# A change to a kernel

A Trainium2 kernel in Tile for eight cores. Each change is traced through the code before it is run; then its result is given, and at the end why.

## The inputs

From the reference program:

~~~python
D_MODEL = 2048
BATCH = 1
SEQ = 256
DEPTH = 1
HEAD_DIM = 128
N_HEADS_TOTAL = D_MODEL // HEAD_DIM
N_HEADS_MOBA = N_HEADS_TOTAL // 2
N_HEADS_SB = N_HEADS_TOTAL - N_HEADS_MOBA
W_MOBA = N_HEADS_MOBA * HEAD_DIM
W_SB = N_HEADS_SB * HEAD_DIM
D_MIX = W_MOBA + W_SB
D_FF = -(-8 * D_MODEL // (3 * 256)) * 256
MOBA_BLOCK = 256
MOBA_TOPK = 3
MOBA_Q_CHUNK = 32
SB_Q_BLOCK = 128
ROPE_THETA = 500000.0
ROT_DIM = HEAD_DIM // 4
RMS_EPS = 1e-6
FFN_RES_SCALE = 0.5
kernel_name = "hybrid_moba_stickbreaking_macaron_block"
_drawn_inputs = setup_float32
def setup_float32(seed: int = 0) -> dict:
    key = jax.random.key(0)
    ks = jax.random.split(key, 20)
    def w(k, shape, fan_in):
        return jax.random.normal(k, shape, jnp.float32) * (fan_in ** -0.5)
    def gain(k, n):
        return 1.0 + 0.02 * jax.random.normal(k, (DEPTH, n), jnp.float32)
    return {
        "x": jax.random.normal(ks[0], (BATCH, SEQ, D_MODEL), jnp.float32),
        "ffn1_pre_g": gain(ks[1], D_MODEL),
        "ffn1_w_gate": w(ks[2], (DEPTH, D_MODEL, D_FF), D_MODEL),
        "ffn1_w_up": w(ks[3], (DEPTH, D_MODEL, D_FF), D_MODEL),
        "ffn1_w_down": w(ks[4], (DEPTH, D_FF, D_MODEL), D_FF),
        "ffn1_post_g": gain(ks[5], D_MODEL),
        "mix_pre_g": gain(ks[6], D_MODEL),
        "w_in": w(ks[7], (DEPTH, D_MODEL, 3 * D_MIX), D_MODEL),
        "moba_out_g": gain(ks[8], W_MOBA),
        "sb_out_g": gain(ks[9], W_SB),
        "w_out": w(ks[10], (DEPTH, D_MIX, D_MODEL), D_MIX),
        "mix_post_g": gain(ks[11], D_MODEL),
        "ffn2_pre_g": gain(ks[12], D_MODEL),
        "ffn2_w_gate": w(ks[13], (DEPTH, D_MODEL, D_FF), D_MODEL),
        "ffn2_w_up": w(ks[14], (DEPTH, D_MODEL, D_FF), D_MODEL),
        "ffn2_w_down": w(ks[15], (DEPTH, D_FF, D_MODEL), D_FF),
        "ffn2_post_g": gain(ks[16], D_MODEL),
    }
def setup_float32(seed=0):
    import zlib
    import numpy as np
    out = dict(_drawn_inputs(seed))
    spreads = {}
    factors = {'ffn1_pre_g': 3.313,
     'ffn1_post_g': 4.795,
     'mix_pre_g': 2.767,
     'moba_out_g': 24.58,
     'sb_out_g': 23.548,
     'mix_post_g': 11.931,
     'ffn2_pre_g': 20.59,
     'ffn2_post_g': 36.637}
    for name, (base, spread) in spreads.items():
        noise = np.random.default_rng([zlib.crc32(name.encode()), seed]).standard_normal(out[name].shape)
        drawn = base * np.exp(spread * noise) if base else spread * noise
        out[name] = __import__('jax').numpy.asarray(drawn.astype(out[name].dtype))
    for name, factor in factors.items():
        out[name] = (out[name] * factor).astype(out[name].dtype)
    return out
def setup_inputs():
    return {k: jnp.asarray(v).astype(jnp.bfloat16) for k, v in setup_float32(0).items()}
~~~

## The kernel

This version passes the check below.

~~~python
from contextlib import ExitStack
import numpy as np
from concourse import mybir
from concourse.masks import make_identity
import concourse.bass as bass
BF = mybir.dt.bfloat16
F32 = mybir.dt.float32
AF = mybir.ActivationFunctionType
ALU = mybir.AluOpType
AX = mybir.AxisListType
EPS = 1e-6
NEG = -1.0e30
def input_shard_spec():
    c = ("core_a", "core_b", "hbm")
    return {
        "ffn1_w_gate": (None, None, c),
        "ffn1_w_up": (None, None, c),
        "ffn1_w_down": (None, c, None),
        "ffn2_w_gate": (None, None, c),
        "ffn2_w_up": (None, None, c),
        "ffn2_w_down": (None, None, c),
        "w_out": (None, None, c),
        "ffn1_post_g": (None, c),
        "mix_post_g": (None, c),
        "ffn2_post_g": (None, c),
    }
def _tables():
    import ml_dtypes
    bf = ml_dtypes.bfloat16
    i = np.arange(128)
    tb = np.zeros((2, 128, 3, 128), np.float32)
    for ty in range(2):
        if ty == 0:
            mz = np.where(i[:, None] <= i[None, :], 0.0, NEG)
        else:
            mz = np.where(i[:, None] < i[None, :], 0.0, NEG)
            tb[ty, :, 2] = np.where(i[:, None] >= i[None, :], -1.0, 0.0)
        tb[ty, :, 0] = mz
        tb[ty, :, 1] = mz.T
    inv = 500000.0 ** (-np.arange(0, 32, 2, dtype=np.float32) / 32)
    ang = np.arange(256, dtype=np.float32)[:, None] * inv[None, :].astype(np.float32)
    cos, sin = np.cos(ang), np.sin(ang)
    rt = np.zeros((2, 128, 130), np.float32)
    for ty in range(2):
        cs, sn = (cos, sin) if ty == 0 else (np.ones_like(cos), np.zeros_like(sin))
        for h in range(2):
            sl = slice(h * 128, (h + 1) * 128)
            rt[ty, :, h * 64:(h + 1) * 64] = np.concatenate([cs[sl], cs[sl], -sn[sl], sn[sl]], axis=1)
        rt[ty, :, 128 + ty] = 1.0
    return tb.reshape(2, 128, 384).astype(bf), rt
GROUPS = [(256, 448), (0, 256)]
TILES = {2: (0, 0), 3: (0, 128), 4: (0, 256), 5: (0, 384), 0: (1, 0), 1: (1, 128)}
ORD = [(t, r) for t in (2, 3, 4) for r in range(8)] + [(5, r) for r in range(4)] + [(t, r) for t in (0, 1) for r in range(8)]
def kernel(tc, ins, outs):
    nc = tc.nc
    out = outs[0]
    x = ins["x"]
    RG = [list(range(8))]
    tbn, rtn = _tables()
    tb_d = nc.inline_tensor(tbn, name="tb_c")
    rt_d = nc.inline_tensor(rtn, name="rt_c")
    pid = nc.sync.partition_id()
    why = "the partition id is in range(8)"
    ty = nc.s_assert_within(pid >> 2, 0, 1, skip_runtime_bounds_check_because=why)
    hp = nc.s_assert_within(pid & 3, 0, 3, skip_runtime_bounds_check_because=why)
    base = nc.s_assert_within(pid * 256 + ty * 2048, 0, 3840, skip_runtime_bounds_check_because=why)
    sync_dep = mybir.DependencyInfo(mybir.DependencyClass.Sync, mybir.DependencyReason.DATA)
    E = mybir.EngineType
    with ExitStack() as st:
        sb = st.enter_context(tc.sbuf_pool(name="sb", bufs=1))
        wk = st.enter_context(tc.sbuf_pool(name="wk", bufs=2))
        w1 = st.enter_context(tc.sbuf_pool(name="w1", bufs=1))
        pm = st.enter_context(tc.psum_pool(name="pm", bufs=4))
        ps = st.enter_context(tc.psum_pool(name="ps", bufs=4))
        def smt(shape, dt=F32):
            return ps.tile(shape, dt, name="sm", tag="sm")
        def mmt(shape):
            return pm.tile(shape, F32, name="mm", tag="mm")
        a_all = [sb.tile([128, 8, 256], BF, name=f"a_all{t}") for t in range(5)]
        a_rem = sb.tile([64, 8, 256], BF, name="a_rem")
        xgd = [sb.tile([128, 8, 256], BF, name=f"xgd{h}") for h in range(2)]
        o_all = [a_all[0], a_all[1]]
        y_all = [a_all[2], a_all[3]]
        SN = ("y", "x1", "o", "w", "x2", "z")
        S = {(n, h): sb.tile([128, 128], F32, name=f"S{n}{h}") for n in SN for h in range(2)}
        ident = sb.tile([128, 128], BF, name="ident")
        make_identity(nc, ident[:])
        for t_ in S.values():
            nc.gpsimd.memset(t_[:], 0.0)
        cc = st.enter_context(tc.collective(
            replica_groups=RG, shared_outs=[t_[:] for t_ in a_all + [a_rem] + xgd + list(S.values())], sems=32))
        sems = iter(cc.sems)
        st.enter_context(tc.manual_schedule(engines={E.PE, E.Activation, E.DVE, E.Pool, E.SP}))
        m8 = sb.tile([128, 16, 256], BF, name="m8")
        xt = m8[:].rearrange("p (a r) f -> p a r f", a=2)
        xv = x[0].rearrange("(a p) (r f) -> p a r f", p=128, r=8)
        flight = []
        def load(o, i, kb, limit=1100):
            d = nc.sync.dma_start(out=o, in_=i)
            tot = 0
            for p, k in reversed(flight):
                tot += k
                if tot >= limit:
                    tc.add_manual_dep(d.ins, p.ins.name, sync_dep, reason="few loads in flight")
                    break
            flight.append((d, kb))
            return d
        G = sb.tile([128, 128], BF, name="G")
        nc.vector.memset(G[:], 0.0)
        G2 = sb.tile([128, 128], BF, name="G2")
        nc.vector.memset(G2[:], 0.0)
        sel = sb.tile([128, 2, 128], F32, name="sel")
        nc.vector.memset(sel[:], 0.0)
        nc.vector.memset(sel[0:8, 1], 1.0 / 1024)
        nc.vector.memset(sel[0:4, 1], 0.0)
        nc.vector.memset(sel[0:4, 0], 1.0 / 1024)
        nc.scalar.dma_start(out=G[0:16, :], in_=ins["ffn1_pre_g"][0].rearrange("(c p) -> c p", p=128))
        for o, n, nm in ((32, 2, "ffn1_post_g"), (64, 2, "mix_post_g")):
            nc.gpsimd.dma_start(out=G[o:o + n, :], in_=ins[nm][0].rearrange("(c p) -> c p", p=128))
        g2row = sb.tile([128, 256], BF, name="g2row")
        nc.gpsimd.dma_start(out=g2row[:], in_=ins["ffn2_post_g"][0:1, :].broadcast_to([128, 256]))
        nc.scalar.preload_act_table_set("natural_log_exp_and_others")
        identF_ = sb.tile([128, 128], F32, name="identF")
        identF = identF_[:]
        nc.vector.tensor_copy(identF, ident[:])
        onesF = sb.tile([128, 128], F32, name="onesF")
        nc.vector.memset(onesF[:], 1.0)
        onesB = sb.tile([128, 128], BF, name="onesB")
        nc.vector.memset(onesB[:], 1.0)
        c1 = sb.tile([128, 128], F32, name="c1")
        nc.vector.memset(c1[:], 4.0 / 2048)
        c2 = sb.tile([128, 128], F32, name="c2")
        nc.vector.memset(c2[:], 1.0 / 2048)
        epsc = sb.tile([128, 2], F32, name="epsc")
        nc.vector.memset(epsc[:, 0:1], EPS)
        nc.vector.memset(epsc[:, 1:2], 4 * EPS)
        def rsqrt(o, i, n, k=0, scale=1.0):
            l = w1.tile([128, 256], F32, name="lnt")
            nc.scalar.activation(l[:, 0:n], i, AF.Ln, scale=scale, bias=epsc[:, k:k + 1])
            nc.scalar.activation(o, l[:, 0:n], AF.Exp, scale=-0.5)
        def ag(d, a, pat="R p f -> S p R f", how="repeat"):
            s = next(sems)
            inc = cc.remote_dma_broadcast_einops(d, a, remote_sem=s, **{how: pat})
            cc.wait_inc(s, inc, acquire=[d])
        def ag_row(key, row):
            ag(S[key][0:8, :], row[:], "R p f -> S (R p) f")
        def mm(o, l, r, start, stop):
            nc.tensor.matmul(o, l, r, start=start, stop=stop, skip_group_check=True)
        rem_copies = {1: [], 2: []}
        xo_tok = sb.tile([128, 2, 256], BF, name="xo_tok")
        tb = sb.tile([128, 3, 128], BF, name="tb")
        rt = sb.tile([128, 130], F32, name="rt")
        def load_small():
            load(xo_tok[:], x[0].rearrange("(a p) f -> p a f", p=128)[:, :, bass.ds(pid * 256, 256)], 128, 9999)
            for o, nm in ((34, "mix_pre_g"), (66, "ffn2_pre_g")):
                load(G[o:o + 2, :], ins[nm][0, bass.ds(pid * 256, 256)].rearrange("(c p) -> c p", p=128), 1, 9999)
            for j, nm in enumerate(("moba_out_g", "sb_out_g")):
                load(G[36 + 2 * j:38 + 2 * j, :], ins[nm][0, bass.ds(hp * 256, 256)].rearrange("(c p) -> c p", p=128), 1, 9999)
            load(tb[:], tb_d[bass.ds(ty, 1), :, :].rearrange("o p (a b) -> p (o a) b", a=3), 96, 9999)
            load(rt[:], rt_d[bass.ds(ty, 1), :, :].rearrange("o p a -> p (o a)"), 65, 9999)
        def load_gu(f):
            W = {}
            for g, (c0, wid) in enumerate(GROUPS):
                for kp in range(4):
                    w = sb.tile([128, 4, 2, wid], BF, tag=f"w{g}{kp}", name=f"w{f}{g}{kp}")
                    if f == 1 and g == 0:
                        load(xt[:, :, 2 * kp:2 * kp + 2], xv[:, :, 2 * kp:2 * kp + 2], 256, 9999)
                    for j, nm in enumerate(("gate", "up")):
                        src = ins[f"ffn{f}_w_{nm}"][0].rearrange("(k p) f -> p k f", p=128)
                        if f == 1:
                            load(w[:, :, j, :], src[:, 4 * kp:4 * kp + 4, c0:c0 + wid], wid, 9999)
                        else:
                            n = 2 if g == 0 else 4
                            for k in range(0, 4, n):
                                load(w[:, k:k + n, j, :], src[:, 4 * kp + k:4 * kp + k + n, c0:c0 + wid], wid * n // 4, 430)
                    W[g, kp] = w
                    if f == 1 and g == 0 and kp == 2:
                        load_small()
                    if g == 0:
                        wr = sb.tile([128, 4, 2, 64], BF, tag=f"wr{kp}", name=f"wr{f}{kp}")
                        rem_copies[f].append((wr, w))
                        W[5, kp] = wr
            return W
        def copy_rem(f, kp):
            wr, w = rem_copies[f][kp]
            nc.vector.tensor_copy(wr[:, :, 0, :], w[:, :, 0, 384:448])
            nc.gpsimd.tensor_copy(wr[:, :, 1, :], w[:, :, 1, 384:448])
        def load_down1():
            src = ins["ffn1_w_down"][0]
            D = {}
            for t in (2, 3, 4, 5, 0, 1):
                n = 64 if t == 5 else 128
                w = sb.tile([128, 2048], BF, tag=f"wd{t}", name=f"wd1{t}")
                if t == 5:
                    nc.gpsimd.memset(w[64:128, :], 0.0)
                load(w[0:n], src[t * 128 if t < 5 else 640:(t * 128 if t < 5 else 640) + n, :], 4 * n)
                D[t] = w
            return D
        def load_down2():
            src = ins["ffn2_w_down"][0].rearrange("(r q) f -> r q f", r=8)
            D = {}
            for t in (2, 3, 4, 5, 0, 1):
                if t == 5:
                    w = sb.tile([128, 4, 256], BF, tag="wd5", name="wd25")
                    rem = src[:, 640:704, :].rearrange("(i two) p f -> two p i f", two=2)
                    for two in range(2):
                        load(w[64 * two:64 * two + 64], rem[two], 128)
                else:
                    w = sb.tile([128, 8, 256], BF, tag=f"wd{t}", name=f"wd2{t}")
                    load(w[:], src[:, t * 128:t * 128 + 128, :].rearrange("r p f -> p r f"), 512)
                D[t] = w
            return D
        W1 = load_gu(1)
        g1 = sb.tile([128, 16], F32, name="g1")
        xg = [sb.tile([128, 4, 256], BF, name=f"xg{i}") for i in range(4)]
        ss0 = sb.tile([128, 2, 4], F32, name="ss0")
        def x_piece(i):
            tp = smt([128, 4, 256], BF)
            for c in range(4):
                for h in range(2):
                    nc.tensor.transpose(tp[:, c, h * 128:(h + 1) * 128],
                                        xt[:, h, 2 * i + c // 2, (c % 2) * 128:(c % 2) * 128 + 128], ident[:])
            if i == 0:
                gps = smt([128, 128], BF)
                nc.tensor.transpose(gps[:, 0:16], G[0:16, :], ident[0:16, 0:16])
                nc.vector.tensor_copy(g1[:], gps[:, 0:16])
            nc.vector.tensor_tensor(out=xg[i][:, 0:3], in0=tp[:, 0:3],
                                    in1=g1[:, 4 * i:4 * i + 3].unsqueeze(2).broadcast_to([128, 3, 256]), op=ALU.mult)
            nc.scalar.activation(xg[i][:, 3, :], tp[:, 3, :], AF.Copy, scale=g1[:, 4 * i + 3:4 * i + 4])
            copy_rem(1, i)
            for h in range(2):
                jk = w1.tile([128, 2, 256], BF, name="jk0")
                nc.scalar.activation(jk[:], xt[:, h, 2 * i:2 * i + 2], AF.Square, accum_out=ss0[:, h, i:i + 1])
        def gu_mm(W, bank, t, c, j, rhs, sl, start, stop):
            g, off = TILES[t]
            if t == 5:
                mm(bank[:, 0, sl], W[5, c // 4][:, c % 4, :, :].rearrange("p a b -> p (a b)"), rhs, start, stop)
            else:
                mm(bank[:, j, sl], W[g, c // 4][:, c % 4, j, off:off + 128], rhs, start, stop)
        def gu_evac(bank, t, R, send=True):
            n = 64 if t == 5 else 128
            gs = wk.tile([128, 256], F32, name="gs", tag="yg")
            us = wk.tile([128, 256], F32, name="us", tag="yn")
            e = wk.tile([128, 256], F32, name="e", tag="xn")
            a = sb.tile([128, 256], BF, name="a_send", tag=f"a_send{t}")
            nc.vector.tensor_tensor(out=gs[:n], in0=bank[:n, 0, :], in1=R[:n], op=ALU.mult)
            nc.scalar.activation(e[:n], gs[:n], AF.Silu)
            if t == 5:
                nc.vector.tensor_tensor(out=us[:n], in0=bank[64:128, 0, :], in1=R[64:128], op=ALU.mult)
            else:
                nc.vector.tensor_tensor(out=us[:n], in0=bank[:, 1, :], in1=R[:], op=ALU.mult)
            nc.vector.tensor_tensor(out=a[:n], in0=us[:n], in1=e[:n], op=ALU.mult)
            if not send:
                if t == 5:
                    nc.gpsimd.memset(a[64:128], 0.0)
            elif t == 5:
                ag(a_rem[:], a[:64])
            else:
                ag(a_all[t][:], a[:])
            return a
        def pack_rem(f):
            ar = sb.tile([128, 4, 256], BF, tag="ar", name=f"ar{f}")
            v = a_rem[:].rearrange("p (i two) f -> two p i f", two=2)
            for two in range(2):
                nc.vector.tensor_copy(ar[64 * two:64 * two + 64], v[two])
            return ar
        R0 = sb.tile([128, 256], F32, name="R0")
        banks = {t: mmt([128, 2, 256]) for t in (2, 3, 4, 5)}
        full = slice(0, 256)
        def g0(c):
            rhs = xg[c // 4][:, c % 4, :]
            for j in range(2):
                for t in (2, 3, 4):
                    gu_mm(W1, banks[t], t, c, j, rhs, full, c == 0 and j == 0, c == 15)
            gu_mm(W1, banks[5], 5, c, 0, rhs, full, c == 0, c == 15)
        x_piece(0)
        for i in range(4):
            g0(4 * i)
            g0(4 * i + 1)
            if i < 3:
                x_piece(i + 1)
            else:
                break
            g0(4 * i + 2)
            g0(4 * i + 3)
        gps = smt([128, 128], BF)
        nc.tensor.transpose(gps[:], G[:], ident[:])
        gT = sb.tile([128, 128], F32, name="gT")
        nc.vector.tensor_copy(gT[:], gps[:])
        gp1, gm, gpm, g2 = gT[:, 32:34], gT[:, 34:36], gT[:, 64:66], gT[:, 66:68]
        xo = [sb.tile([128, 2, 128], F32, name=f"xo{h}") for h in range(2)]
        tp = smt([128, 2, 2, 128], BF)
        for h in range(2):
            for j in range(2):
                nc.tensor.transpose(tp[:, h, j, :], xo_tok[:, h, j * 128:(j + 1) * 128], ident[:])
            nc.vector.tensor_copy(xo[h][:], tp[:, h])
        colM, colS = rt[:, 128:129], rt[:, 129:130]
        gout = sb.tile([128, 2], F32, name="gout")
        nc.vector.tensor_scalar(gout[:], gT[:, 36:38], colM, None, op0=ALU.mult)
        nc.vector.scalar_tensor_tensor(out=gout[:], in0=gT[:, 38:40], scalar=colS, in1=gout[:], op0=ALU.mult, op1=ALU.add)
        flags = sb.tile([128, 2, 128], BF, name="flags")
        nc.vector.tensor_scalar(flags[:, 0], onesB[:], colM, None, op0=ALU.mult)
        nc.vector.tensor_scalar(flags[:, 1], onesB[:], colS, -1.0, op0=ALU.mult, op1=ALU.mult)
        rope = rt[:, 0:128].rearrange("p (h f) -> p h f", h=2)
        MBz = tb[:, 0:1, :].broadcast_to([128, 2, 128])
        MBq, nTri, nOne, fOne = tb[:, 1, :], tb[:, 2, :], flags[:, 1], flags[:, 0]
        g0(14)
        g0(15)
        ssum = sb.tile([128, 2], F32, name="ssum")
        rs0 = sb.tile([128, 2], F32, name="rs0")
        nc.vector.tensor_reduce(out=ssum[:], in_=ss0[:], axis=AX.X, op=ALU.add)
        rsqrt(rs0[:], ssum[:], 2, 0, 1.0 / 2048)
        nc.scalar.preload_act_table_set("silu_and_others")
        dg = sb.tile([128, 2, 128], F32, name="dg")
        for h in range(2):
            nc.vector.tensor_scalar(dg[:, h, :], identF, rs0[:, h:h + 1], None, op0=ALU.mult)
        rp = smt([128, 256])
        mm(rp[:], onesF[:], dg[:].rearrange("p a b -> p (a b)"), True, True)
        nc.vector.tensor_copy(R0[:], rp[:])
        D1 = load_down1()
        wv = ins["w_in"][0].rearrange("(k p) f -> p k f", p=128)
        win = []
        for kp in range(4):
            w = sb.tile([128, 4, 3, 256], BF, name=f"win{kp}")
            for s_ in range(3):
                load(w[:, :, s_, :], wv[:, 4 * kp:4 * kp + 4, bass.ds(base + s_ * 1024, 256)], 256)
            win.append(w)
        for j in range(4):
            load(m8[:, 4 * j:4 * j + 4], ins["w_out"][0].rearrange("(k p) f -> p k f", p=128)[:, 4 * j:4 * j + 4], 256, 430)
        wo = m8
        acts = {}
        for t in (2, 3, 4, 5):
            acts[t] = gu_evac(banks[t], t, R0, False)
        def g1_tile(t):
            b = smt([128, 2, 256])
            for j in range(2):
                for c in range(16):
                    gu_mm(W1, b, t, c, j, xg[c // 4][:, c % 4, :], full, c == 0, c == 15)
            acts[t] = gu_evac(b, t, R0, False)
        g1_tile(0)
        g1_tile(1)
        def col(g, n=128):
            return g.unsqueeze(2).broadcast_to([128, 2, n])
        def row_step(key, sq):
            p = smt([128, 128])
            for ft in range(2):
                mm(p[:], onesB[:], sq[:, ft, :], ft == 0, ft == 1)
            row = sb.tile([1, 128], F32, tag=f"row{key[1]}", name="row")
            nc.scalar.activation(row[:], p[0:1, :], AF.Copy)
            ag_row(key, row)
        def sum_chain(h, *args):
            y = smt([128, 2, 128])
            for r in range(8):
                mm(y[:].rearrange("p a b -> p (a b)"), ident[:], y_all[h][:, r, :], r == 0, r == 7)
            yield from norm_chain(h, y[:], *args)
        def norm_chain(h, y, n1, n2, gain, gnext, cst, k):
            sq = wk.tile([128, 2, 128], BF, name="sqs", tag="sqs")
            yg = wk.tile([128, 2, 128], F32, name="yg", tag="yg")
            yn = wk.tile([128, 2, 128], F32, name="yn", tag="yn")
            xn = wk.tile([128, 2, 128], F32, name="xn", tag="xn")
            nc.scalar.activation(sq[:], y, AF.Square)
            nc.vector.tensor_tensor(out=yg[:], in0=y, in1=col(gain), op=ALU.mult)
            nc.vector.tensor_tensor(out=yn[:], in0=yg[:], in1=col(gnext), op=ALU.mult)
            nc.vector.tensor_tensor(out=xn[:], in0=xo[h][:], in1=col(gnext), op=ALU.mult)
            yield
            row_step((n1, h), sq)
            yield
            p = smt([128, 128])
            mm(p[:], cst[:], S[n1, h][:], True, True)
            R = wk.tile([128, 128], F32, name="Rn")
            rsqrt(R[:], p[:], 128, k)
            Rb = R[:].unsqueeze(1).broadcast_to([128, 2, 128])
            xs = sb.tile([128, 2, 128], BF, tag=f"xs{h}", name=f"xs{n1}{h}")
            nc.vector.tensor_tensor(out=yn[:], in0=yn[:], in1=Rb, op=ALU.mult)
            nc.vector.tensor_tensor(out=xs[:], in0=yn[:], in1=xn[:], op=ALU.add)
            ag(xgd[h][:], xs[:].rearrange("p a b -> p (a b)"))
            nc.vector.tensor_tensor(out=yg[:], in0=yg[:], in1=Rb, op=ALU.mult)
            nc.vector.tensor_tensor(out=xo[h][:], in0=xo[h][:], in1=yg[:], op=ALU.add)
            sq2 = wk.tile([128, 2, 128], BF, name="sqs", tag="sqs")
            nc.scalar.activation(sq2[:], xo[h][:], AF.Square)
            yield
            row_step((n2, h), sq2)
        def run(gen, at):
            n = 0
            for n, _ in enumerate(gen):
                for c in at.get(n, ()):
                    next(c, None)
        def down1(h):
            yp = sb.tile([128, 2048], BF, tag=f"w1{h}", name=f"yp{h}")
            for b in range(4):
                y = mmt([128, 4, 128])
                for n, t in enumerate((2, 3, 4, 5, 0, 1)):
                    for c in range(4):
                        mm(y[:, c, :], D1[t][:, (4 * b + c) * 128:(4 * b + c + 1) * 128],
                           acts[t][:, h * 128:(h + 1) * 128], n == 0 and c == 0, n == 5)
                    yield
                o, i = yp[:, b * 512:(b + 1) * 512], y[:].rearrange("p a b -> p (a b)")
                if b % 2 == 0:
                    nc.vector.tensor_copy(o, i)
                else:
                    nc.scalar.activation(o, i, AF.Copy)
            ag(y_all[h][:], yp[:], "R p (S f) -> S p R f", "rearrange")
        run(down1(0), {})
        nc.scalar.preload_act_table_set("natural_log_exp_and_others")
        cA = sum_chain(0, "y", "x1", gp1, gm, c1, 1)
        run(down1(1), {11: [cA], 15: [cA]})
        next(cA)
        cB = sum_chain(1, "y", "x1", gp1, gm, c1, 1)
        W2 = load_gu(2)
        qkT = [sb.tile([128, 4, 128], BF, name=f"qkT{h}") for h in range(2)]
        vs = [sb.tile([128, 256], BF, name=f"vs{h}") for h in range(2)]
        rs1 = [sb.tile([128, 2], F32, name=f"rs1{h}") for h in range(2)]
        def qkv(h, qk, v):
            for part in range(2):
                for c in range(16):
                    lhs = xgd[h][:].rearrange("p r (a b) -> p (r a) b", a=2)[:, c, :]
                    w = win[c // 4]
                    if part == 0:
                        mm(qk[:].rearrange("p a b -> p (a b)"), lhs, w[:, c % 4, 0:2, :].rearrange("p a b -> p (a b)"), c == 0, c == 15)
                    else:
                        mm(v[:], lhs, w[:, c % 4, 2, :], c == 0, c == 15)
                    yield
        def attn_chain(h, qk, v):
            r = rs1[h]
            sp_ = smt([128, 1])
            mm(sp_[:], S["x1", h][:], c2[:, 0:1], True, True)
            rsqrt(r[:, 0:1], sp_[:], 1)
            nc.vector.tensor_scalar(r[:, 1:2], r[:, 0:1], 128.0 ** -0.25, None, op0=ALU.mult)
            yield
            b = w1.tile([128, 4, 128], BF, name="qkb")
            t1 = w1.tile([128, 4, 32], F32, name="t1")
            t2 = w1.tile([128, 4, 32], F32, name="t2")
            nc.scalar.activation(b[:], qk[:], AF.Copy, scale=r[:, 1:2])
            nc.vector.tensor_tensor(out=t1[:], in0=b[:, :, 0:32], in1=rope[:, h:h + 1, 0:32].broadcast_to([128, 4, 32]), op=ALU.mult)
            nc.vector.tensor_tensor(out=t2[:, :, 0:16], in0=b[:, :, 16:32], in1=rope[:, h:h + 1, 32:48].broadcast_to([128, 4, 16]), op=ALU.mult)
            nc.vector.tensor_tensor(out=t2[:, :, 16:32], in0=b[:, :, 0:16], in1=rope[:, h:h + 1, 48:64].broadcast_to([128, 4, 16]), op=ALU.mult)
            nc.vector.tensor_tensor(out=b[:, :, 0:32], in0=t1[:], in1=t2[:], op=ALU.add)
            yield
            tp = smt([128, 4, 128], BF)
            for j in range(4):
                nc.tensor.transpose(tp[:, j, :], b[:, j, :], ident[:])
            nc.vector.tensor_copy(qkT[h][:], tp[:])
            yield
            nk = h + 1
            Q = qkT[h]
            Z = smt([128, nk, 256])
            for kt in range(nk):
                for hd in range(2):
                    mm(Z[:, kt, hd * 128:(hd + 1) * 128], qkT[kt][:, 2 + hd, :], Q[:, hd, :], kt == 0 and hd == 0, False)
            mm(Z[:, h, :].rearrange("p (a b) -> p a b", a=2), ident[:], MBz, False, True)
            Sc = smt([128, 2, nk * 128])
            for hd in range(2):
                for kt in range(nk):
                    mm(Sc[:, hd, kt * 128:(kt + 1) * 128], Q[:, hd, :], qkT[kt][:, 2 + hd, :], hd == 0 and kt == 0, False)
                mm(Sc[:, hd, h * 128:(h + 1) * 128], ident[:], MBq, False, True)
            e = wk.tile([128, nk, 256], F32, name="zab", tag="zab")
            nc.scalar.activation(e[:], Z[:], AF.Abs)
            nc.scalar.activation(e[:], e[:], AF.Exp, scale=-1.0)
            nc.scalar.activation(e[:], e[:], AF.Ln, bias=1.0)
            m = wk.tile([128, 2], F32, name="mx")
            nc.vector.tensor_reduce(out=m[:], in_=Sc[:], axis=AX.X, op=ALU.max)
            dm = wk.tile([128, 2, 128], BF, name="dm")
            for hd in range(2):
                nc.vector.tensor_scalar(dm[:, hd, :], ident[:], m[:, hd:hd + 1], -1.0, op0=ALU.mult, op1=ALU.mult)
            sp = w1.tile([128, nk, 256], F32, name="spl", tag="spl")
            s1 = w1.tile([128, nk, 256], BF, name="sph", tag="sph")
            s2 = w1.tile([128, nk, 256], BF, name="spw", tag="spw")
            nc.vector.scalar_tensor_tensor(out=sp[:], in0=Z[:], scalar=0.0, in1=e[:], op0=ALU.max, op1=ALU.add)
            nc.vector.tensor_copy(s1[:], sp[:])
            nc.vector.tensor_tensor(out=s2[:], in0=sp[:], in1=s1[:], op=ALU.subtract)
            yield
            nc.scalar.activation(vs[h][:], v[:], AF.Copy, scale=r[:, 0:1])
            for kt in range(nk):
                mm(Z[:, kt, :], fOne, dm[:].rearrange("p a b -> p (a b)"), False, False)
                for n, s_ in enumerate((s1, s2)):
                    mm(Z[:, kt, :], nTri, s_[:, kt, :], False, kt == h and n == 1)
                    if kt < h:
                        mm(Z[:, kt, :], nOne, s_[:, h, :], False, n == 1)
            aT = w1.tile([128, nk, 256], BF, name="aT", tag="aT")
            nc.scalar.activation(aT[:], Z[:], AF.Exp)
            yield
            D = smt([128, 256])
            for kt in range(nk):
                mm(D[:], fOne, aT[:, kt, :], kt == 0, kt == h)
            O = smt([128, 2, 128])
            for hd in range(2):
                for kt in range(nk):
                    mm(O[:, hd, :], vs[kt][:, hd * 128:(hd + 1) * 128], aT[:, kt, hd * 128:(hd + 1) * 128], kt == 0, kt == h)
            rd = wk.tile([128, 256], F32, name="rd", tag="rd")
            nc.scalar.activation(rd[:], D[:], AF.Ln, bias=colS)
            nc.scalar.activation(rd[:], rd[:], AF.Exp, scale=-1.0)
            og = sb.tile([128, 2, 128], BF, name=f"og{h}")
            for hd in range(2):
                nc.vector.scalar_tensor_tensor(out=og[:, hd], in0=O[:, hd], scalar=gout[:, hd:hd + 1],
                                               in1=rd[:, hd * 128:(hd + 1) * 128], op0=ALU.mult, op1=ALU.mult)
            ag(o_all[h][:], og[:].rearrange("p a b -> p (a b)"))
            o = w1.tile([128, 2, 128], F32, name="ob")
            osq = wk.tile([128, 2, 128], BF, name="sqs", tag="sqs")
            nc.vector.tensor_tensor(out=o[:], in0=O[:], in1=rd[:].rearrange("p (a b) -> p a b", a=2), op=ALU.mult)
            nc.scalar.activation(osq[:], o[:], AF.Square)
            yield
            row_step(("o", h), osq)
        def w_out(h, P):
            for ft in range(2):
                for g in range(2):
                    for n in range(8):
                        c = g * 8 + n
                        mm(P[:, g, ft, :], wo[:, c, ft * 128:(ft + 1) * 128],
                           o_all[h][:, c // 2, (c % 2) * 128:(c % 2) * 128 + 128], n == 0, n == 7)
            rp_ = smt([128, 2, 128])
            for g in range(2):
                mm(rp_[:, g, :], sel[:, g, :], S["o", h][:], True, True)
            R = wk.tile([128, 2, 128], F32, name="Rab", tag="rd")
            rsqrt(R[:].rearrange("p a b -> p (a b)"), rp_[:].rearrange("p a b -> p (a b)"), 256)
            w = wk.tile([128, 2, 2, 128], F32, name="zab", tag="zab")
            nc.vector.tensor_tensor(out=w[:], in0=P[:], in1=R[:].unsqueeze(2).broadcast_to([128, 2, 2, 128]), op=ALU.mult)
            nc.vector.tensor_tensor(out=w[:, 0], in0=w[:, 0], in1=w[:, 1], op=ALU.add)
            return w[:, 0]
        qkA, vA = mmt([128, 4, 128]), mmt([128, 256])
        tA = attn_chain(0, qkA, vA)
        run(qkv(0, qkA, vA), {0: [cA], 2: [cB], 4: [cB], 8: [cB], 12: [tA], 15: [tA], 20: [cB], 27: [tA], 31: [tA]})
        qkB, vB = mmt([128, 4, 128]), mmt([128, 256])
        tB = attn_chain(1, qkB, vB)
        run(qkv(1, qkB, vB), {7: [tA], 9: [tB, tA], 13: [tA], 15: [tB], 28: [tB], 31: [tB]})
        PA = mmt([128, 2, 2, 128])
        wA = w_out(0, PA)
        cA = norm_chain(0, wA, "w", "x2", gpm, g2, c2, 0)
        next(tB)
        next(cA)
        next(cA)
        next(tB)
        next(cA)
        next(tB, None)
        for kp in range(4):
            copy_rem(2, kp)
        next(cA, None)
        wB = w_out(1, mmt([128, 2, 2, 128]))
        cB = norm_chain(1, wB, "w", "x2", gpm, g2, c2, 0)
        next(cB)
        R2 = sb.tile([128, 256], F32, name="R2")
        def norm2(h):
            p = smt([128, 128])
            mm(p[:], c2[:], S["x2", h][:], True, True)
            rsqrt(R2[:, h * 128:(h + 1) * 128], p[:], 128)
        def gu_half(bank, t, h):
            for j in range(1 if t == 5 else 2):
                for c in range(16):
                    rhs = xgd[h][:].rearrange("p r (a b) -> p (r a) b", a=2)[:, c, :]
                    gu_mm(W2, bank, t, c, j, rhs, slice(h * 128, h * 128 + 128), c == 0, c == 15)
                    yield
        FIRST = (2, 3, 4, 5)
        banks = {t: mmt([128, 2, 256]) for t in FIRST}
        run(gu_half(banks[2], 2, 0), {3: [cB], 20: [cB]})
        run(gu_half(banks[3], 3, 0), {20: [cB]})
        norm2(0)
        for t in FIRST[2:]:
            run(gu_half(banks[t], t, 0), {})
        xh = sb.tile([128, 2, 2, 128], BF, name="xh")
        for h in range(2):
            nc.vector.tensor_copy(xh[:, h], xo[h][:])
        run(gu_half(banks[2], 2, 1), {})
        norm2(1)
        nc.scalar.preload_act_table_set("silu_and_others")
        for t in FIRST:
            if t != 2:
                run(gu_half(banks[t], t, 1), {})
            gu_evac(banks[t], t, R2)
        D2 = load_down2()
        for t in (0, 1):
            b = smt([128, 2, 256])
            for h in range(2):
                run(gu_half(b, t, h), {})
            gu_evac(b, t, R2)
            if t == 0:
                ar2 = pack_rem(2)
                tp = smt([128, 2, 256], BF)
                for h in range(2):
                    for j in range(2):
                        nc.tensor.transpose(tp[:, h, j * 128:(j + 1) * 128], xh[:, h, j, :], ident[:])
                x2t = sb.tile([128, 2, 256], F32, name="x2t")
                nc.vector.tensor_copy(x2t[:], tp[:])
        nc.scalar.preload_act_table_set("natural_log_exp_and_others")
        def down_tok(h, z):
            for n, (t, r) in enumerate(ORD):
                src = ar2 if t == 5 else a_all[t]
                mm(z[:], src[:, r, h * 128:(h + 1) * 128], D2[t][:, r, :], n == 0, n == 43)
                yield
        def out_chain(h, z):
            zf = wk.tile([128, 1], F32, name="zf")
            jk = w1.tile([128, 256], BF, name="jk")
            zg = w1.tile([128, 256], F32, name="zg")
            nc.scalar.activation(jk[:], z[:], AF.Square, accum_out=zf[:])
            nc.vector.tensor_tensor(out=zg[:], in0=z[:], in1=g2row[:], op=ALU.mult)
            yield
            p = smt([128, 128])
            mm(p[:], zf[:].broadcast_to([128, 128]), identF, True, True)
            row = sb.tile([1, 128], F32, tag=f"row{h}", name="row")
            nc.scalar.activation(row[:], p[0:1, :], AF.Copy)
            ag_row(("z", h), row)
            yield
            p = smt([128, 1])
            mm(p[:], S["z", h][:], c1[:, 0:1], True, True)
            s = wk.tile([128, 1], F32, name="fs")
            rsqrt(s[:], p[:], 1, 1)
            fo = sb.tile([128, 256], BF, name=f"fo{h}")
            nc.vector.scalar_tensor_tensor(out=fo[:], in0=zg[:], scalar=s[:], in1=x2t[:, h, :], op0=ALU.mult, op1=ALU.add)
            ag(xgd[h][:], fo[:])
            nc.sync.dma_start(out=out[0, h * 128:(h + 1) * 128, :].rearrange("p (r f) -> p r f", r=8), in_=xgd[h][:])
        z0, z1 = mmt([128, 256]), mmt([128, 256])
        run(down_tok(0, z0), {})
        cA = out_chain(0, z0)
        next(cA)
        run(down_tok(1, z1), {7: [cA], 25: [cA]})
        next(cA, None)
        cB = out_chain(1, z1)
        for _ in range(3):
            next(cB, None)
        next(cB, None)
~~~

## The check

Each version is built for the chip and then run in the instruction-level simulator with its race detector on. The run must end, and the outputs must be finite and agree with the reference within bounds. A version can fail by a data race, a semaphore race, a deadlock, NaN or inf, wrong values, a read of memory that it has not written, or a refusal by the build. The simulator fills memory that was never written with NaN and refuses most reads of bytes that still belong to an earlier tile. Tile gives a tile its slot at its first write; tiles of one tag take their slots in the order in which the code first writes them, while other ready work may be reordered; a deadlock over slots is found when the kernel is built.

## Change 1, to the kernel above

~~~diff
--- before.py
+++ after.py
@@ -204,10 +204,11 @@
                     w = sb.tile([128, 4, 256], BF, tag="wd5", name="wd25")
                     rem = src[:, 640:704, :].rearrange("(i two) p f -> two p i f", two=2)
                     for two in range(2):
-                        load(w[64 * two:64 * two + 64], rem[two], 128)
+                        load(w[64 * two:64 * two + 64], rem[two], 128, 300)
                 else:
                     w = sb.tile([128, 8, 256], BF, tag=f"wd{t}", name=f"wd2{t}")
-                    load(w[:], src[:, t * 128:t * 128 + 128, :].rearrange("r p f -> p r f"), 512)
+                    for r in (0, 4):
+                        load(w[:, r:r + 4], src[r:r + 4, t * 128:t * 128 + 128, :].rearrange("r p f -> p r f"), 256, 300)
                 D[t] = w
             return D
         W1 = load_gu(1)
@@ -323,7 +324,7 @@
         for kp in range(4):
             w = sb.tile([128, 4, 3, 256], BF, name=f"win{kp}")
             for s_ in range(3):
-                load(w[:, :, s_, :], wv[:, 4 * kp:4 * kp + 4, bass.ds(base + s_ * 1024, 256)], 256)
+                load(w[:, :, s_, :], wv[:, 4 * kp:4 * kp + 4, bass.ds(base + s_ * 1024, 256)], 256, 430)
             win.append(w)
         for j in range(4):
             load(m8[:, 4 * j:4 * j + 4], ins["w_out"][0].rearrange("(k p) f -> p k f", p=128)[:, 4 * j:4 * j + 4], 256, 430)
@@ -331,14 +332,23 @@
         acts = {}
         for t in (2, 3, 4, 5):
             acts[t] = gu_evac(banks[t], t, R0, False)
-        def g1_tile(t):
-            b = smt([128, 2, 256])
+        for t in (0, 1):
+            acts[t] = sb.tile([128, 256], BF, name="a_send", tag=f"a_send{t}")
+        def g1_half(t, h):
+            b = smt([128, 2, 128])
+            sl = slice(h * 128, h * 128 + 128)
             for j in range(2):
                 for c in range(16):
-                    gu_mm(W1, b, t, c, j, xg[c // 4][:, c % 4, :], full, c == 0, c == 15)
-            acts[t] = gu_evac(b, t, R0, False)
-        g1_tile(0)
-        g1_tile(1)
+                    gu_mm(W1, b, t, c, j, xg[c // 4][:, c % 4, sl], slice(0, 128), c == 0, c == 15)
+            gs = wk.tile([128, 128], F32, name="gs", tag="yg")
+            us = wk.tile([128, 128], F32, name="us", tag="yn")
+            e = wk.tile([128, 128], F32, name="e", tag="xn")
+            nc.vector.tensor_tensor(out=gs[:], in0=b[:, 0], in1=R0[:, sl], op=ALU.mult)
+            nc.scalar.activation(e[:], gs[:], AF.Silu)
+            nc.vector.tensor_tensor(out=us[:], in0=b[:, 1], in1=R0[:, sl], op=ALU.mult)
+            nc.vector.tensor_tensor(out=acts[t][:, sl], in0=us[:], in1=e[:], op=ALU.mult)
+        for t in (0, 1):
+            g1_half(t, 0)
         def col(g, n=128):
             return g.unsqueeze(2).broadcast_to([128, 2, n])
         def row_step(key, sq):
@@ -386,25 +396,36 @@
                 for c in at.get(n, ()):
                     next(c, None)
         def down1(h):
-            yp = sb.tile([128, 2048], BF, tag=f"w1{h}", name=f"yp{h}")
-            for b in range(4):
-                y = mmt([128, 4, 128])
-                for n, t in enumerate((2, 3, 4, 5, 0, 1)):
-                    for c in range(4):
-                        mm(y[:, c, :], D1[t][:, (4 * b + c) * 128:(4 * b + c + 1) * 128],
-                           acts[t][:, h * 128:(h + 1) * 128], n == 0 and c == 0, n == 5)
-                    yield
-                o, i = yp[:, b * 512:(b + 1) * 512], y[:].rearrange("p a b -> p (a b)")
+            yp = sb.tile([128, 2048], BF, tag=f"w0{h}", name=f"yp{h}")
+            y = [mmt([128, 4, 128]) for _ in range(4)]
+            def prod(n, t, b):
+                for c in range(4):
+                    mm(y[b][:, c, :], D1[t][:, (4 * b + c) * 128:(4 * b + c + 1) * 128],
+                       acts[t][:, h * 128:(h + 1) * 128], n == 0 and c == 0, n == 5)
+            def evac(b):
+                o, i = yp[:, b * 512:(b + 1) * 512], y[b][:].rearrange("p a b -> p (a b)")
                 if b % 2 == 0:
                     nc.vector.tensor_copy(o, i)
                 else:
                     nc.scalar.activation(o, i, AF.Copy)
+            seq = list(enumerate((2, 3, 4, 5, 0, 1)))
+            if h == 0:
+                order = [(n, t, b) for n, t in seq[:4] for b in range(4)] + [(n, t, b) for b in range(4) for n, t in seq[4:]]
+            else:
+                order = [(n, t, b) for b in range(4) for n, t in seq]
+            for n, t, b in order:
+                prod(n, t, b)
+                yield
+                if n == 5:
+                    evac(b)
             ag(y_all[h][:], yp[:], "R p (S f) -> S p R f", "rearrange")
         run(down1(0), {})
+        for t in (0, 1):
+            g1_half(t, 1)
         nc.scalar.preload_act_table_set("natural_log_exp_and_others")
         cA = sum_chain(0, "y", "x1", gp1, gm, c1, 1)
-        run(down1(1), {11: [cA], 15: [cA]})
         next(cA)
+        run(down1(1), {4: [cA], 13: [cA], 21: [cA]})
         cB = sum_chain(1, "y", "x1", gp1, gm, c1, 1)
         W2 = load_gu(2)
         qkT = [sb.tile([128, 4, 128], BF, name=f"qkT{h}") for h in range(2)]
@@ -518,10 +539,10 @@
             return w[:, 0]
         qkA, vA = mmt([128, 4, 128]), mmt([128, 256])
         tA = attn_chain(0, qkA, vA)
-        run(qkv(0, qkA, vA), {0: [cA], 2: [cB], 4: [cB], 8: [cB], 12: [tA], 15: [tA], 20: [cB], 27: [tA], 31: [tA]})
+        run(qkv(0, qkA, vA), {5: [tA], 9: [cB], 14: [cB], 15: [tA], 26: [cB], 31: [tA]})
         qkB, vB = mmt([128, 4, 128]), mmt([128, 256])
         tB = attn_chain(1, qkB, vB)
-        run(qkv(1, qkB, vB), {7: [tA], 9: [tB, tA], 13: [tA], 15: [tB], 28: [tB], 31: [tB]})
+        run(qkv(1, qkB, vB), {0: [cB], 3: [tA], 9: [tB, tA], 13: [tA], 15: [tB], 20: [tA], 28: [tB], 31: [tB]})
         PA = mmt([128, 2, 2, 128])
         wA = w_out(0, PA)
         cA = norm_chain(0, wA, "w", "x2", gpm, g2, c2, 0)
~~~

### Trace

1. The diff, in order.
- `load_down2`: the limit becomes 300, and each `wd{t}` load splits into two halves of four `r` slots. Tags `wd0`..`wd5` are kept.
- `win` loads: the limit goes from 1100 to 430.
- `g1_tile` becomes `g1_half(t, h)`: a [128,2,128] PSUM tile of tag `sm`, `wk` tags `yg`/`yn`/`xn` with 128 columns, and `acts[0]`, `acts[1]` declared first and filled by halves.
- `down1`: `yp` moves from tag `w1{h}` to `w0{h}`. Four `mm` banks are taken together, with a new loop order for h=0.
- After `run(down1(0), {})`, `g1_half(t, 1)` is called for t = 0, 1. `next(cA)` moves ahead of `down1(1)`, with `cA` hooks at 4, 13, 21.
- The `qkv` hooks for `cB` and `tA` are re-timed, and the one for `cA` is gone.

2. Split loads. For t=2, `r` takes 0 and 4. The destination `w[:, 0:4]` is [128,4,256]. The source `src[0:4, 256:384, :]` rearranged to `p r f` is also [128,4,256]. The second trip covers 4:8, so all eight slots are written before `down_tok` reads `D2[t][:, r, :]`. Tile `t == 5` still fills partitions 0:64 and 64:128.

3. Can the tighter limits form a cycle? `load` walks `reversed(flight)` and depends on an entry already appended. With 256s and limit 300, the sums run 256, 512, so the dependency falls on the second load back. For the first `win` load the previous entry is a 512, and 512 ≥ 430 picks it at once. Every edge points to an earlier load on the same issuing engine. No cycle.

4. `g1_half`. For t=0, h=0 the right side is `xg[c // 4][:, c % 4, 0:128]`, and the output `bank[:, j, slice(0,128)]` is 128 columns. The tile is 1 KiB, inside one bank. Does the j=1 `start` spoil j=0? The loop has `j` outside `c`, so all 16 products of j=0 are in before j=1's first. The Trainium skill's PSUM page says the start clears written-bits, not data, so the finished j=0 sums stay. Each evacuation `tensor_tensor` has one PSUM input, `b[:, 0]` or `b[:, 1]`, with `R0[:, sl]` from SBUF, which is legal on VectorE. Tags `yg`/`yn`/`xn` already held 1024-byte tiles; these are 512.

5. Is any column of `acts[0]` or `acts[1]` read unwritten? `down1(0)` reads `acts[t][:, 0:128]`, which `g1_half(t, 0)` writes for both t before it. `down1(1)` reads 128:256, which `g1_half(t, 1)` writes ahead of it. Tag `a_send{t}` is taken again only in the second `gu_evac`, after `down1(1)`. Closed.

6. Does the later `g1_half` find its weights? TILES gives tiles 0 and 1 group 1, tags `w10`..`w13`. Under the old tag `yp0` would need `w10` while `g1_half(t, 1)` still reads it. The new tag is `w00`/`w01`, group 0, read by tiles 2, 3, 4 and by `copy_rem(1, i)`, all issued before. Slot `w00` is 4·2·448·2 = 7168 bytes; `yp` needs 4096. The order on `w00` is W1, `yp0`, W2, and on `w01` it is W1, `yp1`, W2. `load_gu(2)` stands after both sends, so neither slot waits on a later instruction.

7. `down1` banks. Each `y[b]` is 4·128·4 = 2048 bytes, one bank, and `pm` has 4. For h=0 the order starts (0,2,b=0..3), and ends with (4,0,3),(5,1,3). In each bank only n=0, c=0 has start; c=1..3 find bits clear and overwrite, and later n accumulate. Banks interleave but a start touches only its own bank. Each bank gets n=0..5 in order. `evac(b)` follows the n=5 yield, including b=3 after the final yield, because `run` exhausts the generator. The send of `yp` follows all four.

8. Slots across `down1(0)`, `down1(1)`, `qkv`. The four earlier `banks` were consumed by `gu_evac`. `down1(1)` writes `y[0]` after `evac(0)` of h=0 was issued. `qkA`, `vA`, `qkB`, `vB` make four, and `PA` comes after their readers. No fifth live tile.

9. Generator counts. `cA` (three yields, four steps): 1 before `down1(1)`, then at 4, 13, 21 of 24 yields, so it finishes. `cB`: 9, 14, 26, then 0 in the second run, four. `tA`: 5, 15, 31, then 3, 9, 13, 20, seven. `tB`: 9, 15, 28, 31, then three `next` calls, seven.

10. Are the moved reads behind their producers?
- `tA` step 1 reads `S["x1", 0]`, sent at 21 of `down1(1)`.
- `tA` step 2 at 15 follows the 16th `part == 0` product.
- `cB` step 1 reads `y_all[1]`, sent at the end of `down1(1)`.
- `qkv(1)` reads `xgd[1]`, sent at 26 of the first run.
- `tB` step 1 at 9 reads `S["x1", 1]`, sent at 0.
- `tA` step 5 at 9 reads `vA`, complete at 31 of the first run.
- `tB` step 4 uses `qkT[0]` from `tA` step 3.

11. Does a two-buffer or one-buffer tag lock? `sqs`: `cB` sq (9 to 14), `cB` sq2 (26 to 0), `tA` osq (13 to 20); the third takes the first's slot, free since 14. `qkb` in `w1`: `tA` writes at 15 and reads to 31; `tB` writes at 15 of the next run. `spl`/`sph`/`spw`: `tA` 3 to 9, `tB` at 31. `sm`: Z lives from 3 to 9, beside Sc, then `sp_`; D and O come after step 5 frees Z. Four suffice.

12. Could a peer overwrite a buffer still being read? `xgd[0]` is written again only by the "w" chain, which needs every core's `o` row; that row follows `tA` step 5's read of `vA`, hence all of `qkv(0)`. `a_all[3]` as `y_all[1]` is read by `cB` step 1, and second-phase sends into it need `xgd` data that come after it. Calls to `ag` number the same, so the 32 semaphores still suffice.

13. Activation tables: the last Silu of this phase, in `g1_half(1, 1)`, precedes the preload of the log and exp set. That fits.

14. Weighing. No fault emerged. The riskiest access is `yp` in `w00`/`w01` with group 1 weights read late; it closes because `TILES[0]` and `TILES[1]` use group 1 and `load_gu(2)` stands after both sends. What remains uncertain is the race detector's view of remote writes, whose chain of waits looks intact. The forecast is a pass.

Verdict before the run: it passes the check (chance of passing: 86 in 100).

### Result

The version passed the check.

## Why change 1 passed

A near version produced NaN or inf:

~~~text
concourse.bass_interp.WorkerFailure: Worker process crashed during simulation: 1 (exit code 1), 2 (exit code 1), 3 (exit code 1), 4 (exit code 1), 5 (exit code 1), 6 (exit code 1), 7 (exit code 1), 8 (exit code 1)
Worker 1 raised bass_rust.NonfiniteError: dt.float32@sm_1175_set:[[512, 128], [1, 512]]_acted has 131 nonfinite elements, 0.19989013671875%
(The other workers' errors are in this exception's `raised`, and on stderr.)
~~~

From that version to this one:

~~~diff
--- before.py
+++ after.py
@@ -543,5 +543,5 @@
         qkB, vB = mmt([128, 4, 128]), mmt([128, 256])
         tB = attn_chain(1, qkB, vB)
-        run(qkv(1, qkB, vB), {7: [tA], 9: [tB, tA], 13: [tA], 15: [tB], 28: [tB], 31: [tB]})
+        run(qkv(1, qkB, vB), {0: [cB], 3: [tA], 9: [tB, tA], 13: [tA], 15: [tB], 20: [tA], 28: [tB], 31: [tB]})
         PA = mmt([128, 2, 2, 128])
         wA = w_out(0, PA)
~~~

The riskiest place is the hand-kept count of generator steps. `norm_chain` has three yields and a closing `row_step((n2, h), sq2)`, so `cB` needs four calls; `attn_chain` has six yields and needs seven. The first `qkv` run gives `cB` calls at 9, 14 and 26 and `tA` calls at 5, 15 and 31. The new second dictionary supplies the rest: `0: [cB]`, and 3, 9, 13, 20 for `tA`. `0: [cB]` also sends the row before `tB` at 9 reads `S["x1", 1]`.

The near version's dictionary has no `cB` and only three `tA` calls. Its fourth `cB` step is never executed, so `S["x1", 1]` keeps the zeros of `nc.gpsimd.memset(t_[:], 0.0)`. Then `rsqrt` gives 1/sqrt(1e-6) = 1000, and queries and keys of the second half are scaled by that value times `128.0 ** -0.25`, about 297. The message names an `sm` tile of 128 by 512, the shape of `Z` at `nk` = 2, after an activation: likely `Exp`. Likely the bf16 `dm` misses the huge maximum by enough to overflow; 131 elements, against 256 query-head pairs, fits. The missing seventh `tA` step would also leave `S["o", 0]` zero (that alone: not run). The rule comes from the code: `run` advances a hooked generator only where the dictionary says.

On a chip. No chip run of this version is shown, and a pass in the simulator leaves that open.

The trace in hindsight. The forecast was right. Steps 9 and 10 decided it: step 9 counts "`cB`: 9, 14, 26, then 0 in the second run, four" and seven calls for `tA`, and step 10 puts the row of `S["x1", 1]` at 0, before `tB` at 9. Recounted, both hold, and they are exactly what the near version lacks. Step 14 ranked `yp` in `w00`/`w01` as the riskiest access; the supplied failure lies in the hooks instead, which the trace had already closed. Two clauses of the trace are false, without harm. Step 8 says that `PA` comes after the readers of `qkA`, `vA`, `qkB` and `vB`, but `vB` is read by the first `next(tB)`, which stands after `w_out(0, PA)`; `PA` can take the slot of `qkA`, whose reader ran at 15 of the first run, so there is still no fifth live tile. Step 12 says that `xgd[0]` is written again only by the "w" chain, but `out_chain` also sends `fo` into it, later. The pass settles the doubt in step 14 about the detector's view of remote writes, for the simulator only.

To carry over. When a change re-times hooks that drive generators, count each generator's yields plus its closing part against all its calls across the runs, and check that the last part, here a row send, comes before its reader: a missed send leaves the memset zeros in place and no wait reports it.
